# A change to a kernel

A Trainium2 kernel in raw Bass. Each change is traced through the code before it is run; then its result is given, and at the end why.

## The inputs

From the reference program:

~~~python
D_MODEL = 2048
BATCH = 1
SEQ = 256
DEPTH = 1
GMLP_CHUNK = 128
GMLP_GROUPS = 4
GMLP_GROUP_DIM = 128
GMLP_WIDTH = GMLP_GROUPS * GMLP_GROUP_DIM
DN_HEADS = 8
DN_HEAD_DIM = 128
DN_WIDTH = DN_HEADS * DN_HEAD_DIM
DN_CONV = 4
DN_CHUNK = 64
XA_HEADS = 4
XA_HEAD_DIM = 128
XA_WIDTH = XA_HEADS * XA_HEAD_DIM
N_MEM = 256
MIX_WIDTH = GMLP_WIDTH + DN_WIDTH + XA_WIDTH
EPS = 1e-6
SEG_WIDTHS = (GMLP_WIDTH, GMLP_WIDTH, GMLP_WIDTH,
              DN_WIDTH, DN_WIDTH, DN_WIDTH, DN_WIDTH, DN_HEADS, DN_HEADS,
              XA_WIDTH, XA_WIDTH)
IN_WIDTH = sum(SEG_WIDTHS)
SPLIT_POINTS = tuple(sum(SEG_WIDTHS[:i + 1]) for i in range(len(SEG_WIDTHS) - 1))
CHUNK = 64
Q_BLOCK = 2 * CHUNK
HEAD_DIM = 128
SB_HEADS = 8
FOX_HEADS = 8
SB_WIDTH = SB_HEADS * HEAD_DIM
FOX_WIDTH = FOX_HEADS * HEAD_DIM
IN_SPLITS = [SB_WIDTH, SB_WIDTH, SB_WIDTH,
             FOX_WIDTH, FOX_WIDTH, FOX_WIDTH,
             FOX_HEADS,
             D_MODEL, D_MODEL]
PEER_HEADS = 8
def setup_inputs(seed=0):
    out = dict(first_inputs(seed))
    for name, value in second_inputs(seed + 1).items():
        if name != "x":
            out[name + "_2"] = value
    return out
def setup_inputs(seed=0):
    import zlib
    import numpy as np
    out = dict(_drawn_inputs(seed))
    spreads = {}
    factors = {'mem_norm_g': 4.917,
     'norm_mix_gain_2': 2.681,
     'norm_final_gain_2': 7.358,
     'norm_ffn_gain_2': 4.768}
    for name, (base, spread) in spreads.items():
        noise = np.random.default_rng([zlib.crc32(name.encode()), seed]).standard_normal(out[name].shape)
        drawn = base * np.exp(spread * noise) if base else spread * noise
        out[name] = __import__('jax').numpy.asarray(drawn.astype(out[name].dtype))
    for name, factor in factors.items():
        out[name] = (out[name] * factor).astype(out[name].dtype)
    return out
~~~

## The kernel

This version passes the check below. Parts that the changes do not touch are left out, as marked.

~~~python
import concourse.bass as bass
from concourse import mybir
from concourse.alu_op_type import AluOpType as ALU
from contextlib import ExitStack
F32 = mybir.dt.float32
F32R = mybir.dt.float32r
U32 = mybir.dt.uint32
BF16 = mybir.dt.bfloat16
ACT = mybir.ActivationFunctionType
AX = mybir.AxisListType.X
P = 128
D = 2048
KT = D // P
S = 256
TT = S // P
EPS = 1e-6
SCALE = float(P) ** -0.5
# ... lines 18 to 20 left out
XA_HEADS = 4
GROUPS = 4
CHUNK = 64
CHUNKS = S // CHUNK
LEVELS = 6
TAPS = 4
TOPK = 16
RING = 4
HALF = KT // 2
ONEHOTS = 16
# ... lines 31 to 36 left out
U_KV = 0
U_IN = U_KV + KV_UNITS
# ... lines 39 to 46 left out
IDENT, ONES, TRI_LE, TRI_LT, TRI_GT, C64_LE, C64_GT, IOTA, LEVEL0 = range(9)
NCONST = LEVEL0 + LEVELS
# ... lines 49 to 52 left out
def shape_constants():
# ... lines 54 to 56 left out
    rows = [a == b, a >= 0 * b, a <= b, a < b, a > b, same & (a <= b), same & (a > b), 0 * a + b]
    for lev in range(LEVELS):
# ... lines 59 to 84 left out
def program(nc, ap, out, g_dram):
    ctx = ExitStack()
    with ctx:
        base = [16512]
        def at(name, shape, off, dt=F32):
            return nc.alloc_sbuf_tensor_at(name, shape, dt, offset=off)
# ... lines 91 to 95 left out
        def sem(name):
            return ctx.enter_context(nc.semaphore(name))
        K = 1024
        raw = at("raw", [P, RING, KT, P], take(32 * K))
        X = at("X", [P, KT, S], take(16 * K))
        o_T = take(16 * K)
        T16 = at("T16", [P, KT, S], o_T)
        o_hi, o_lo = take(16 * K), take(16 * K)
# ... lines 104 to 109 left out
        cst = at("cst", [P, NCONST, P], take(NCONST * 512))
        gains = at("gains", [P, 6, KT], take(6 * KT * 4))
        cw = at("cw", [P, 24, TAPS], take(24 * TAPS * 4))
        wab_hi = at("wab_hi", [P, KT, 24], take(KT * 24 * 4), F32R)
        wab_lo = at("wab_lo", [P, KT, 24], take(KT * 24 * 4), F32R)
        small = at("small", [P, 48], take(192))
        rstd = at("rstd", [P, S], take(S * 4))
        o_A = base[0]
        assert all((o - o_whi) % 1024 == 1024 - 64 for o in (o_T, o_hi, o_lo, o_A))
        A = lambda k: o_A + int(k * K)
        def c(n):
            return cst[:, n, :]
        ab_bias, a_log, f_bias, eps = small[:, 16:32], small[:, 32:40], small[:, 40:48], small[:, 9:10]
        ident = c(IDENT)
        ones = c(ONES)
        mixed = at("mixed", [P, KT, S], A(0))
        qkv = at("qkv", [P, 24, S], A(16))
        cq = at("cq", [P, XA_HEADS, S], A(40))
        gv = at("gv", [P, GROUPS, S], A(44))
# ... lines 129 to 135 stand in the diff
        mem_lo = at("mem_lo", [P, KT, S], A(48), F32R)
        wab = at("wab", [P, KT, 24], A(64.5))
        rstd_x = at("rstd_x", [P, S], A(66))
# ... lines 139 to 151 left out
        vt = at("vt", [P, GROUPS, TT, P], o_T)
        vsq = at("vsq", [P, GROUPS, S], o_T + 4 * K)
        mean = at("mean", [P, S], o_T + 8 * K)
        wst = at("wst", [P, GROUPS, P], o_T + 10 * K)
# ... lines 156 to 167 stand in the diff
        odn = at("odn", [P, 8, S], o_lo)
# ... lines 169 to 175 stand in the diff
        gbt = at("gbt", [P, TT, 2, 8], sm + 128)
# ... lines 177 to 184 stand in the diff
        decay = at("decay", [P, 8], sm + 832 + 2 * K)
        qk_sq = at("qk_sq", [P, 8, S], o_T)
        qk_rs = at("qk_rs", [P, 8, S], o_T + 8 * K)
        qa = at("qa", [P, 8, S], o_T)
# ... lines 189 to 231 left out
        banks = ctx.enter_context(nc.psum_tensor("banks", [P, 8, 512], F32))
        unit_ps = banks[:, 0:2, :]
        ps = banks[:, 2:8, :]
        psf = ps.rearrange("p b n -> p (b n)")
# ... lines 236 to 240 left out
        ps_a = banks[:, 4:8, :].rearrange("p b n -> p (b n)")
        ps_b = banks[:, 0:4, :].rearrange("p b n -> p (b n)")
        raw_in = [sem(f"raw_in{r}") for r in range(RING)]
        hi_ready, lo_ready, pe_half = sem("hi_ready"), sem("lo_ready"), sem("pe_half")
        evac = [sem("evac0"), sem("evac1")]
# ... lines 246 to 250 left out
        conv_used, beat = sem("conv_used"), sem("beat")
        signals = {}
        def sg(name):
            if name not in signals:
                signals[name] = sem(name)
            return signals[name]
# ... lines 257 to 259 left out
        GH = HEADS // 2
        SCORES = GH * 3 * P
        at_banks = [psf[:, g * SCORES:(g + 1) * SCORES] for g in range(2)]
# ... lines 263 to 270 stand in the diff
        block = ctx.enter_context(nc.Block())
        @block.sync
        def _(sp):
# ... lines 274 to 276 left out
            def load(src, u0, i, j):
# ... lines 278 to 281 left out
                sp.dma_start(raw[:, j, :, :].rearrange("p k m -> p (k m)"),
                             src[bass.ds(n, 1)].rearrange("a p n -> p (a n)")).then_inc(raw_in[j], 16)
# ... lines 284 to 317 left out
        def _(pool):
            def lower(u0, u1):
                with pool.Fori(u0 // RING, u1 // RING) as i:
                    for j in range(RING):
                        for h in range(2):
                            s = (2 * j + h) % 4
                            pool.wait_ge(hi_ready, i * 8 + (2 * j + h + 1))
                            pool.tensor_tensor(wlo[:, s, :, :], raw[:, j, h * HALF:(h + 1) * HALF, :],
                                               whi[:, s, :, :].bitcast(F32), ALU.subtract).then_inc(lo_ready, 1)
# ... lines 327 to 333 stand in the diff
            step = Chain(act, a_chain)
            def conv_half(i, u0, d, h):
                j = d % RING
                if h == 0:
                    act.wait_ge(raw_in[j], i * 16 + 16 * ((u0 + d) // RING + 1))
                lead = i * 8 + (2 * (u0 + d) + h - 3)
                if not (isinstance(i, int) and lead <= 0):
                    act.wait_ge(pe_half, lead)
                act.activation(whi[:, (2 * j + h) % 4, :, :], raw[:, j, h * HALF:(h + 1) * HALF, :],
                               ACT.Copy).then_inc(hi_ready, 1)
            def conv_unit(i, u0, d):
                for h in range(2):
                    conv_half(i, u0, d, h)
            def segment(u0, n, body=None, first=False, after=None):
                def run(i):
                    for j in range(RING):
                        if u0 + j + 1 < U_END or not isinstance(i, int):
                            conv_unit(i, u0, j + 1)
                        if body:
                            body(i, j, u0)
                        if after and j in after:
                            after[j]()
                if after is not None:
                    assert n == RING
                    return run(0)
                if body and not first:
                    return evicted_segment(u0, n, body)
                if first:
                    run(0)
                with act.Fori(1 if first else 0, n // RING) as i:
                    run(i)
# ... lines 365 to 444 left out
            cz = mixed[:, 12:16, :]
# ... lines 446 to 452 left out
            act.activation(gbt[:, :, 1, :], gbt[:, :, 1, :], ACT.Sigmoid).then_inc(sg("beta"), 1)
# ... lines 454 to 460 left out
            def centred_squares():
                act.wait_ge(sg("ln_centred"), 1)
                act.activation(vsq[:], gv[:], ACT.Square).then_inc(sg("ln_sq"), 1)
            segment(U_IN + 24, 4, into(mixed[:, 8:12, :], ACT.Silu), after={1: centred_squares})
            def exp_sums():
                act.wait_ge(sg("gcol_in"), 1)
                act.activation(ecol[:], gcol[:], ACT.Exp).then_inc(sg("ecol"), 1)
            def layer_std():
                act.wait_ge(sg("ln_sqsum"), 1)
                rsqrt_of(rstd[:], psf[:, 1536:1536 + S], GROUPS * P).then_inc(sg("ln_std"), 1)
# ... lines 471 to 523 stand in the diff
                rsqrt_of(odn_rs[:, :, cols], scan_ss.rearrange("p (h n) -> p h n", h=8), P).then_inc(sg("odn_rs"), 1)
            for cch in range(CHUNKS):
                pr = slice(CHUNK * (cch % 2), CHUNK * (cch % 2) + CHUNK)
# ... lines 527 to 567 left out
            def forget_weights(g, t):
                act.wait_ge(sg("fx_max"), g + 1)
                for n in range(t * GH, (t + 1) * GH):
                    src = za_g[g][:, n * P:(n + 1) * P] if n < GH else za_g[g][:, GH * P + (n - GH) * S:GH * P + (n - GH + 1) * S]
                    col = slice(2 * GH * g + n, 2 * GH * g + n + 1)
# ... lines 573 to 685 left out
        def _(dve):
# ... lines 687 to 714 left out
            def normed_unit(u0, u, dst, by, scale=None):
# ... lines 716 to 719 left out
                else:
                    ins = dve.scalar_tensor_tensor(dst, src, scale, by[:], ALU.mult, ALU.mult)
                ins.then_inc(evac[u % 2], 1)
            def segment(u0, n, body):
                with dve.Fori(0, n // RING) as i:
                    for j in range(RING):
                        dve.wait_ge(pe_half, i * 8 + (2 * (u0 + j) + 2))
                        body(i, j).then_inc(evac[j % 2], 1)
            def blk(t, i, j):
                return t[:, bass.ds(i * RING + j, 1), :]
            def into(dst, scale=None):
                def body(i, j):
                    src = unit_ps[:, j % 2:j % 2 + 1, 0:S]
# ... lines 733 to 736 left out
            def tile_sum(dst, src, done=None):
                ins = dve.tensor_reduce(dst, src.rearrange("p k n -> p n k"), AX, ALU.add)
# ... lines 739 to 776 left out
            f3 = lambda t: t[:].rearrange("p a n -> p (a n)")
# ... lines 778 to 783 left out
            dve.scalar_tensor_tensor(g_, g_, -1.0, decay[:].unsqueeze(1).broadcast_to([P, TT, 8]), ALU.mult, ALU.mult).then_inc(sg("g_col"), 1)
            dve.wait_ge(sg("xa_exp"), 8)
            step(dve.reciprocal(rs[:, 0:8], rs[:, 0:8]))
            dve.tensor_tensor(xa_p[:], xa_p[:], rs[:, 0:8].unsqueeze(2).broadcast_to([P, 8, S]), ALU.mult).then_inc(sg("xa_norm"), 1)
# ... lines 788 to 790 left out
            dve.tensor_tensor(mixed[:, 12:16, :].rearrange("p h n -> p (h n)"), psf[:, 0:1024],
                              mixed[:, 12:16, :].rearrange("p h n -> p (h n)"), ALU.mult).then_inc(sg("xa_done"), 1)
            dve.wait_ge(sg("ln_sum"), 1)
            step(dve.tensor_scalar(mean[:], psf[:, 1024:1024 + S], 1.0 / (GROUPS * P), None, ALU.mult))
            dve.tensor_tensor(gv[:], gv[:], mean[:].unsqueeze(1).broadcast_to([P, GROUPS, S]), ALU.subtract).then_inc(sg("ln_centred"), 1)
            dve.wait_ge(tab_ld, 32)
            dve.tensor_tensor(wst[:], wst[:], c(TRI_LE).unsqueeze(1).broadcast_to([P, GROUPS, P]), ALU.mult).then_inc(sg("ws_masked"), 1)
            dve.wait_ge(sg("gsum_mm"), 1)
# ... lines 799 to 888 stand in the diff
                dve.wait_ge(sg("odn_rs"), cch + 1)
                step(dve.scalar_tensor_tensor(o, o, small[:, 0:1], odn_rs[:, :, cols], ALU.mult, ALU.mult))
                dve.tensor_tensor(gate, gate, o, ALU.mult).then_inc(sg("mixed_done"), 1)
            dve.wait_ge(sg("egl"), 1)
# ... lines 893 to 898 stand in the diff
                dve.tensor_copy(vn[cch % 2][pr, 0:4, :].rearrange("p h n -> p (h n)"), val[cch // 2][pr, 0:512]).then_inc(sg("vnew"), 1)
                for h4 in range(0, 8, 4) if cch < CHUNKS - 1 else ():
                    dve.wait_ge(sg("ds_mm"), 2 * cch + h4 // 4 + 1)
# ... lines 902 to 905 left out
                    for h in range(h4, h4 + 4):
                        ins = dve.scalar_tensor_tensor(st[(cch + 1) % 2][:, h, :], st[cch % 2][:, h, :], egl[:, h, cch:cch + 1],
                                                       scan_ds[:, h * P:(h + 1) * P], ALU.mult, ALU.add)
                    ins.then_inc(sg("state"), 1)
                dve.wait_ge(sg("o_mm"), cch + 1)
                dve.tensor_copy(odn[:, :, cch * CHUNK:(cch + 1) * CHUNK], scan_o.rearrange("p (h n) -> p h n", h=8)).then_inc(sg("o_out"), 1)
# ... lines 912 to 1212 left out
        def _(pe):
            def mm(o, lhsT, rhs, start=True, stop=True, **k):
                return nc.tensor.matmul(o, lhsT, rhs, start=start, stop=stop, **k)
# ... lines 1216 to 1271 left out
            def unit(u, hi=xhi, lo=xlo, fresh=None, between=None):
                unit_body(u - u % 2, u % 2, hi, lo, u // 2, False, fresh, between)
            def segment(u0, n, paired=False, hi=xhi, lo=xlo, fresh=None, between=None):
                for j in range(2):
                    unit_body(u0, j, hi, lo, u0 // 2, paired, fresh if j == 0 or paired else None, between if j == 0 else None, j == 1 and u0 + 1 in PAUSED)
                with pe.Fori(1, n // 2) as i:
                    for j in range(2):
                        unit_body(i * 2 + u0, j, hi, lo, i + u0 // 2, paired)
# ... lines 1280 to 1297 left out
            def tr(o, i, idn=None):
                return nc.tensor.transpose(o, i, ident if idn is None else idn)
# ... lines 1300 to 1353 left out
            pe.wait_ge(evac[0], (U_IN + 20) // 2)
            pe.wait_ge(evac[1], (U_IN + 20) // 2)
# ... lines 1356 to 1365 left out
            for t in range(TT):
                for x, m in enumerate((C64_LE, C64_GT)):
                    z = mm(psf[:, 768 + (2 * t + x) * 8:768 + (2 * t + x + 1) * 8], c(m), gbt[:, t, 0, :])
            z.then_inc(sg("gsum_mm"), 1)
            pe.wait_ge(sg("ln_sq"), 1)
# ... lines 1371 to 1447 stand in the diff
                        pe.wait_ge(sg("inv_upd"), lev * 4 + (g - 1))
                    for n in range(4 * g, 4 * g + 4):
                        mm(pq(g)[0][:, (n % 4) * P:(n % 4 + 1) * P], qt[:, n, :], xt[:, n, :])
# ... lines 1451 to 1459 stand in the diff
                mm(bank[rows], zeros[:, 0:rows.stop - rows.start], zeros, True, False)
# ... lines 1461 to 1466 stand in the diff
                        clear(val[t][:, b * 512:(b + 1) * 512], rows_)
            for t, rows_ in ((1, halves[1]), (1, halves[0]), (0, halves[1]), (0, halves[0])):
                first_chunk = t == 0 and rows_ == halves[0]
# ... lines 1470 to 1476 stand in the diff
                    pe.wait_ge(sg("odn_rs"), cch)
                mm(scan_ss, ones, odn_sq[:, :, cch * CHUNK:(cch + 1) * CHUNK]).then_inc(sg("odn_ss"), 1)
            pe.wait_ge(sg("q_decayed"), 1)
            o = lambda h: scan_o[:, h * CHUNK:(h + 1) * CHUNK]
            for cch in range(CHUNKS):
                t, po = cch // 2, CHUNK * (cch % 2)
                pr = slice(po, po + CHUNK)
                if cch:
                    for h in range(8):
                        if h % 4 == 0:
                            pe.wait_ge(sg("state"), 2 * (cch - 1) + h // 4 + 1)
                        z = mm(val[t][pr, h * P:(h + 1) * P], kcd[:, 2 * h + t, pr], st[cch % 2][:, h, :], False, last(h))
                    z.then_inc(sg("vnew_mm"), 1)
# ... lines 1490 to 1496 stand in the diff
                if cch < CHUNKS - 1:
                    for h in range(8):
                        z = mm(scan_ds[:, h * P:(h + 1) * P], kd[:, 2 * h + t, :], vn[cch % 2][:, h, :])
# ... lines 1500 to 1522 left out
            def values_by_token(v, g):
                for n in range(2 * GH):
                    z = tr(at_banks[g][:, n * P:(n + 1) * P], v[:, GH * g + n // 2, (n % 2) * P:(n % 2 + 1) * P])
                z.then_inc(sg("vt_mm"), 1)
# ... lines 1527 to 1533 left out
            def logits(g):
                b = at_banks[g]
                for h in range(GH):
                    for t, o, n in ((0, b[:, h * P:(h + 1) * P], P), (1, b[:, GH * P + h * S:GH * P + (h + 1) * S], S)):
                        sl = slice(t * P, (t + 1) * P)
# ... lines 1539 to 1550 left out
            def units(u0, u1):
                for u in range(u0, u1):
                    unit(U_IN2 + u)
# ... lines 1554 to 1661 left out
def kernel(**inputs):
# ... lines 1663 to 1665 left out
    def units(w):
        k, n = w.shape
        return w.reshape(k // P, P, n // P, P).transpose(2, 1, 0, 3).reshape(n // P, P, k)
# ... lines 1669 to 1676 left out
    u, v, z, dq, dk, dv, dz, da, db, cq, cz = (seg(i) for i in range(11))
    w2 = x["w_in_2"][0]
    cuts2 = np.cumsum([0] + [1024] * 6 + [8, 2048, 2048])
    qa, ka, va, qb, kb, vb, fl, ga, gb = (w2[:, cuts2[i]:cuts2[i + 1]] for i in range(9))
# ... lines 1681 to 1684 left out
    small = np.stack([x["dn_dt_bias"][0], np.zeros(8, np.float32), x["dn_a_log"][0], x["b_forget_2"][0]])
    arrays = {
        "mem": features(x["mem"][0]),
        "x": features(x["x"][0]),
# ... lines 1689 to 1695 stand in the diff
        "gmlp_ln": np.concatenate([column(x["gmlp_ln_g"][0]), column(x["gmlp_ln_b"][0])], 1),
        "ws": x["gmlp_ws"][0].transpose(2, 0, 1),
# ... lines 1698 to 1704 stand in the diff
        "w_out2": units(x["w_out_2"][0]),
        "w_q": units(x["w_query_2"][0]),
        "w_exp": np.concatenate([(up if kind == "up" else down)[e] for kind, e in ORDER]),
# ... lines 1708 to 1712 left out
    g_dram = nc.dram_tensor("gates", (16, P, P * 16), F32, kind="Internal").ap()
# ... lines 1714 to 1717 left out
~~~

## The check

Each version is built for the chip and then run in the instruction-level simulator with its race detector on. The run must end, and the outputs must be finite and agree with the reference within bounds. A version can fail by a data race, a semaphore race, a deadlock, NaN or inf, wrong values, a read of memory that it has not written, or a refusal by the build. The simulator fills memory that was never written with NaN and refuses most reads of bytes that still belong to an earlier tile.

## Change 1, to the kernel above

~~~diff
--- before.py
+++ after.py
@@ -129,7 +129,6 @@
         gz = at("gz", [P, GROUPS, S], A(48))
         mk = at("mk", [P, XA_HEADS, S], A(20))
         mvt = at("mvt", [P, TT, XA_HEADS, P], A(56))
-        ycv = at("ycv", [P, 2, S], A(62.25))
         mem_in = at("mem_in", [P, KT, S], A(16))
         mem_sq = at("mem_sq", [P, KT, S], A(0))
         mem_hi = at("mem_hi", [P, KT, S], A(32), F32R)
@@ -156,12 +155,13 @@
         bs_rows = at("bs_rows", [P, GROUPS, P], o_T + 12 * K)
         kbg = at("kbg", [P, 16, P], o_hi)
         kd = at("kd", [P, 16, P], o_hi + 8 * K)
-        at_ = at("at_", [P, 16, P], o_lo)
+        at_ = at("at_", [P, 16, P], o_T)
         ait = at("ait", [P, 16, P], o_lo + 8 * K)
-        pt = at("pt", [P, 16, P], o_T)
+        pt = at("pt", [P, 16, P], o_lo)
         qt = at("qt", [P, 16, P], o_T + 8 * K)
         dec = at("dec", [P, 16, P], A(40))
-        xt = at("xt", [P, 16, P], A(56))
+        xt = at("xt", [P, 16, P], A(40))
+        lev_a = at("lev_a", [P, 16, P], A(56))
         expr = at("expr", [P, 8, S], A(48))
         st = [at("st0", [P, 8, P], A(48)), at("st1", [P, 8, P], A(56))]
         vn = [at("vn0", [P, 8, P], A(52)), at("vn1", [P, 8, P], A(60))]
@@ -169,7 +169,7 @@
         odn_sq = at("odn_sq", [P, 8, S], o_T)
         odn_rs = at("odn_rs", [P, 8, S], A(40))
         vb = at("vb", [P, 16, P], A(32))
-        kcd = at("kcd", [P, 16, P], A(24))
+        kcd = at("kcd", [P, 16, P], A(16))
         sm = A(64.5)
         nx = at("nx", [P, 16], sm)
         rs = at("rs", [P, 16], sm + 64)
@@ -177,8 +177,9 @@
         gcol = at("gcol", [P, TT, 2, 8], sm + 256)
         ecol = at("ecol", [P, TT, 2, 8], sm + 384)
         bex = at("bex", [P, TT, 8], sm + 512)
-        gc8 = at("gc8", [8, S], sm + 640)
-        bt8 = at("bt8", [8, S], sm + 640 + K)
+        gc8 = at("gc8", [8, S], A(52))
+        bt8 = at("bt8", [8, S], A(53))
+        ycv = at("ycv", [P, 2, S], sm + 640)
         ab16 = at("ab16", [16, S], sm + 640)
         egl = at("egl", [P, 8, CHUNKS], sm + 640 + 2 * K)
         splus = at("splus", [P, TT, 8], sm + 768 + 2 * K)
@@ -263,8 +264,10 @@
         FORGET = 5 * 512
         za_g = [za[:].rearrange("p h n -> p (h n)")[:, g * SCORES:(g + 1) * SCORES] for g in range(2)]
         zb_g = [zb[:].rearrange("p h n -> p (h n)")[:, g * SCORES:(g + 1) * SCORES] for g in range(2)]
-        val = (banks[:, 6:8, :].rearrange("p b n -> p (b n)"), banks[:, 0:2, :].rearrange("p b n -> p (b n)"))
-        scan_o, scan_ds, scan_ss = banks[:, 2, :], banks[:, 3:5, :].rearrange("p b n -> p (b n)"), banks[:, 5, :]
+        val = (banks[:, 2:4, :].rearrange("p b n -> p (b n)"), banks[:, 4:6, :].rearrange("p b n -> p (b n)"))
+        scan_o, scan_ds, scan_ss = banks[:, 6, :], banks[:, 0:2, :].rearrange("p b n -> p (b n)"), banks[:, 7, :]
+        pair_ps = (banks[:, 6:8, :].rearrange("p b n -> p (b n)"), scan_ds)
+        row_dram = [g_dram[0, n:n + 1, :] for n in range(2)]
         def pq(g):
             two = banks[:, 6:8, :] if g % 2 == 0 else banks[:, 0:2, :]
             return two[:, 0, :], two[:, 1, :]
@@ -327,7 +330,7 @@
             lower(0, U_OUT)
             pool.wait_ge(sg("exp_row"), 1)
             pool.wait_ge(sg("qk"), 1)
-            pool.tensor_tensor(qkv[:, 0:8, :], qkv[:, 0:8, :], expr[:], ALU.mult).then_inc(sg("q_decayed"), 1)
+            pool.tensor_tensor(qkv[:, 8:16, :], qkv[:, 8:16, :], expr[:], ALU.mult).then_inc(sg("q_decayed"), 1)
             lower(U_OUT, U_END)
         @block.scalar
         def _(act):
@@ -471,53 +474,58 @@
             def head_squares(w):
                 if w == 0:
                     act.wait_ge(sg("sgu"), 1)
+                act.wait_ge(conv_used, 8 * w + 8)
                 act.activation(qk_sq[:], qkv[:, 8 * w:8 * w + 8, :], ACT.Square).then_inc(sg("qk_sq"), 1)
             def head_norms(w):
                 act.wait_ge(sg("qk_ss"), w + 1)
                 if w:
                     act.wait_ge(sg("qk_scaled"), w)
                 rsqrt_of(qk_rs[:].rearrange("p h n -> p (h n)"), ps_a, 1).then_inc(sg("qk_rs"), 1)
-            def conv_quad(i, after={}):
-                for j in range(RING):
-                    conv_unit(i, U_IN + 28, j + 1)
-                    if i or j:
-                        n = i * RING + j - 1
-                        act.wait_ge(evac[n % 2], (U_IN + 28 + n) // 2 + 1)
-                        act.activation(qkv[:, bass.ds(i * RING + (j - 1), 1), :], ycv[:, (j + 1) % 2:(j + 1) % 2 + 1, :], ACT.Silu
-                                       ).then_inc(conv_used, 1)
-                    if j in after:
-                        after[j]()
-            conv_quad(0, {1: layer_std, 2: exp_sums})
-            conv_quad(1)
-            conv_quad(2)
-            conv_quad(3, {1: lambda: head_squares(0)})
-            conv_quad(4, {1: lambda: head_norms(0), 2: lambda: head_squares(1)})
-            conv_quad(5, {2: lambda: head_norms(1)})
+            def store_rows():
+                for n, rows in enumerate((gc8, bt8)):
+                    act.dma_start(row_dram[n].rearrange("a (h n) -> (a h) n", h=8), rows[:]).then_inc(sg("rows_out"), 16)
+            def load_rows():
+                act.wait_ge(sg("rows_out"), 2 * 16)
+                act.wait_ge(sg("v_t"), 1)
+                for n, rows in enumerate((dec, lev_a)):
+                    act.dma_start(rows[:].rearrange("p a n -> p (a n)"), row_dram[n].broadcast_to([P, 8 * S])).then_inc(sg("rows_in"), 16)
+            def exp_rows():
+                act.wait_ge(sg("rows_in"), 2 * 16)
+                act.wait_ge(sg("gmlp_gated"), 1)
+                act.activation(expr[:].rearrange("p h n -> p (h n)"), dec[:].rearrange("p a n -> p (a n)"), ACT.Exp).then_inc(sg("exp_row"), 1)
+            def exp_differences():
+                act.wait_ge(sg("dec_arg"), 2)
+                act.activation(dec[:], dec[:], ACT.Exp).then_inc(sg("dec_exp"), 1)
+            beside = {2: (layer_std,), 3: (exp_sums, store_rows), 9: (load_rows,), 11: (lambda: head_squares(0),),
+                      14: (lambda: head_norms(0), exp_rows), 16: (lambda: head_squares(1),),
+                      17: (lambda: head_norms(1), exp_differences)}
+            for n in range(24):
+                conv_unit(0, U_IN + 28, n + 1)
+                if n:
+                    act.wait_ge(evac[(n - 1) % 2], (U_IN + 28 + n - 1) // 2 + 1)
+                    act.activation(qkv[:, n - 1, :], ycv[:, (n - 1) % 2, :], ACT.Silu).then_inc(conv_used, 1)
+                for work in beside.get(n, ()):
+                    work()
             act.wait_ge(evac[1], U_OUT // 2)
             act.activation(qkv[:, 23, :], ycv[:, 1, :], ACT.Silu).then_inc(conv_used, 1)
-            act.wait_ge(sg("dec_arg"), 16)
-            act.activation(expr[:].rearrange("p h n -> p (h n)"), ps_a, ACT.Exp).then_inc(sg("exp_row"), 1)
-            act.activation(dec[:], dec[:], ACT.Exp).then_inc(sg("dec_exp"), 1)
-            act.wait_ge(sg("k_t"), 1)
-            act.wait_ge(sg("kbg"), 2)
-            for n in range(16):
-                h, t = n // 2, n % 2
-                act.activation(kd[:, n, :], ps_b[:, n * P:(n + 1) * P], ACT.Copy, scale=ecol[:, t, 1, h:h + 1]).then_inc(sg("kd"), 1)
-            act.wait_ge(sg("v_dt"), 1)
-            for n in range(16):
-                h, t = n // 2, n % 2
-                act.activation(vb[:, n, :], ps_b[:, n * P:(n + 1) * P], ACT.Copy, scale=gbt[:, t, 1, h:h + 1]).then_inc(sg("vb"), 1)
             for g in range(4):
                 act.wait_ge(sg("inv_p0"), g + 1)
                 act.activation(pt[:, 4 * g:4 * g + 4, :].rearrange("p a n -> p (a n)"), ps[:, g, :], ACT.Copy
                                ).then_inc(sg("inv_upd"), 1)
+            act.wait_ge(sg("qk_out"), 2)
             with act.Fori(1, LEVELS) as lev:
                 for g in range(4):
                     act.wait_ge(sg("inv_x"), lev * 4 + (g - 3))
                     act.activation(xt[:, 4 * g:4 * g + 4, :].rearrange("p a n -> p (a n)"), ps[:, g, :], ACT.Copy
                                    ).then_inc(sg("inv_xc"), 1)
-            act.wait_ge(sg("kcd_mm"), 1)
-            act.activation(kcd[:].rearrange("p a n -> p (a n)"), psf[:, 0:2048], ACT.Copy, scale=-1.0).then_inc(sg("kcd"), 1)
+            act.wait_ge(sg("k_t"), 1)
+            for n in range(16):
+                h, t = n // 2, n % 2
+                act.activation(kd[:, n, :], psf[:, n * P:(n + 1) * P], ACT.Copy, scale=ecol[:, t, 1, h:h + 1]).then_inc(sg("kd"), 1)
+            act.wait_ge(sg("v_dt"), 1)
+            for n in range(16):
+                h, t = n // 2, n % 2
+                act.activation(vb[:, n, :], psf[:, n * P:(n + 1) * P], ACT.Copy, scale=gbt[:, t, 1, h:h + 1]).then_inc(sg("vb"), 1)
             def odn_norm(cch):
                 cols = slice(cch * CHUNK, (cch + 1) * CHUNK)
                 act.wait_ge(sg("odn_ss"), cch + 1)
@@ -799,90 +807,101 @@
             step(dve.tensor_copy(gc8[:], psf[0:8, 512:512 + S]))
             step(dve.tensor_copy(bt8[:], psf[0:8, 256:512]))
             dve.tensor_copy(gcol[:].rearrange("p a b h -> p (a b h)"), psf[:, 768:800]).then_inc(sg("gcol_in"), 1)
-            def conv(i):
-                for j in range(RING):
-                    ps_ = unit_ps[:, j % 2, :]
-                    w = lambda k: cw[:, bass.ds(i * RING + j, 1), k:k + 1].rearrange("p a k -> p (a k)")
-                    y = ycv[:, j % 2, :]
-                    if j >= 2 or i:
-                        dve.wait_ge(conv_used, i * 4 + (j - 1))
-                    dve.wait_ge(pe_half, i * 8 + (2 * (U_IN + 28 + j) + 2))
-                    step(dve.tensor_scalar(y, ps_[:, 0:S], w(TAPS - 1), None, ALU.mult))
-                    for late in range(1, TAPS):
-                        ins = dve.scalar_tensor_tensor(y[:, late:], ps_[:, 0:S - late], w(TAPS - 1 - late), y[:, late:], ALU.mult, ALU.add)
-                        if late < TAPS - 1:
-                            step(ins)
-                        else:
-                            ins.then_inc(evac[j % 2], 1)
+            def conv(n):
+                ps_ = unit_ps[:, n % 2, :]
+                w = lambda k: cw[:, n, k:k + 1]
+                y = ycv[:, n % 2, :]
+                if n >= 2:
+                    dve.wait_ge(conv_used, n - 1)
+                dve.wait_ge(pe_half, 2 * (U_IN + 28 + n) + 2)
+                step(dve.tensor_scalar(y, ps_[:, 0:S], w(TAPS - 1), None, ALU.mult))
+                for late in range(1, TAPS):
+                    ins = dve.scalar_tensor_tensor(y[:, late:], ps_[:, 0:S - late], w(TAPS - 1 - late), y[:, late:], ALU.mult, ALU.add)
+                    if late < TAPS - 1:
+                        step(ins)
+                    else:
+                        ins.then_inc(evac[n % 2], 1)
             def scale_heads(w):
                 t = qkv[:, 8 * w:8 * w + 8, :]
                 dve.wait_ge(sg("qk_rs"), w + 1)
-                dve.scalar_tensor_tensor(t, qk_rs[:], (SCALE, 1.0)[w], t, ALU.mult, ALU.mult).then_inc(sg("qk_scaled"), 1)
-            conv(0)
-            dve.wait_ge(sg("ecol"), 1)
-            step(dve.tensor_tensor(bex[:], gbt[:, :, 1, :], ecol[:, :, 0, :], ALU.mult))
-            dve.wait_ge(sg("ln_std"), 1)
-            step(dve.tensor_tensor(gv[:], gv[:], rstd[:].unsqueeze(1).broadcast_to([P, GROUPS, S]), ALU.mult))
-            for g in range(GROUPS):
-                ins = dve.tensor_scalar(gv[:, g, :], gv[:, g, :], small[:, 1 + g:2 + g], small[:, 5 + g:6 + g], ALU.mult, ALU.add)
-            ins.then_inc(sg("ln_out"), 1)
-            conv(1)
-            dve.wait_ge(sg("v_t"), 1)
-            dve.tensor_copy(vt[:].rearrange("p g a n -> p (g a n)"), psf[:, 2048:3072]).then_inc(sg("v_tc"), 1)
-            conv(2)
-            dve.wait_ge(sg("sgu"), 1)
-            oa = mixed[:, 0:4, :].rearrange("p g n -> p (g n)")
-            spatial = psf[:, 1024:2048].rearrange("p (g a n) -> p g a n", g=GROUPS, a=TT)
-            step(dve.tensor_tensor(spatial, spatial, bs_rows[:].unsqueeze(2).broadcast_to([P, GROUPS, TT, P]), ALU.add))
-            dve.tensor_tensor(oa, psf[:, 1024:2048], oa, ALU.mult).then_inc(sg("gmlp_out"), 1)
-            dve.wait_ge(sg("gmlp_out"), 1)
-            step(dve.tensor_tensor(oa, oa, gz[:].rearrange("p g n -> p (g n)"), ALU.mult))
-            conv(3)
-            conv(4)
-            scale_heads(0)
-            conv(5)
-            scale_heads(1)
+                dve.scalar_tensor_tensor(t, qk_rs[:], (1.0, SCALE)[w], t, ALU.mult, ALU.mult).then_inc(sg("qk_scaled"), 1)
             v4 = lambda t: t[:].rearrange("p (h a) n -> p h a n", a=2)
-            pk = ps_b.rearrange("p (h a n) -> p h a n", h=8, a=2)
-            dve.wait_ge(sg("row_bc"), 1)
-            for h in range(8):
-                for t in range(TT):
-                    dve.tensor_scalar(dec[:, 2 * h + t, :], ps_a[:, h * S + t * P:h * S + (t + 1) * P],
-                                      gcol[:, t, 0, h:h + 1], 0.0, ALU.subtract, ALU.min).then_inc(sg("dec_arg"), 1)
-            dve.wait_ge(sg("k_t"), 1)
-            for t in range(TT):
-                dve.tensor_tensor(v4(kbg)[:, :, t, :], pk[:, :, t, :], bex[:, t, :].unsqueeze(2).broadcast_to([P, 8, P]), ALU.mult).then_inc(sg("kbg"), 1)
-            dve.wait_ge(sg("dec_exp"), 1)
-            step(dve.tensor_tensor(dec[:], dec[:], c(C64_LE).unsqueeze(1).broadcast_to([P, 16, P]), ALU.mult))
-            dve.wait_ge(sg("kk"), 1)
-            dve.tensor_tensor(f3(at_), ps_a, f3(dec), ALU.mult).then_inc(sg("kk_out"), 1)
-            dve.wait_ge(sg("qk"), 1)
-            dve.tensor_tensor(f3(ait), ps_a, f3(dec), ALU.mult).then_inc(sg("qk_out"), 1)
-            dve.wait_ge(sg("exp_row"), 1)
-            dve.tensor_copy(egl[:], expr[:].rearrange("p h (c n) -> p h c n", n=CHUNK)[:, :, :, CHUNK - 1]).then_inc(sg("egl"), 1)
-            dve.wait_ge(sg("beta_bc"), 1)
-            dve.wait_ge(sg("kk_out"), 1)
             four = lambda t, g: t[:, 4 * g:4 * g + 4, :]
             flat4 = lambda t, g: four(t, g).rearrange("p a n -> p (a n)")
-            for g in range(4):
-                step(dve.tensor_tensor(flat4(at_, g), ps_b[:, g * 512:(g + 1) * 512], flat4(at_, g), ALU.mult))
-                step(dve.tensor_tensor(four(dec, g), four(at_, g), c(LEVEL0).unsqueeze(1).broadcast_to([P, 4, P]), ALU.mult))
-                dve.tensor_tensor(four(qt, g), ident.unsqueeze(1).broadcast_to([P, 4, P]), four(dec, g), ALU.subtract).then_inc(sg("inv_q0"), 1)
-            dve.wait_ge(sg("inv_q0"), 4)
-            for g in range(4):
-                dve.tensor_tensor(four(dec, g), four(at_, g), c(LEVEL0 + 1).unsqueeze(1).broadcast_to([P, 4, P]), ALU.mult).then_inc(sg("inv_a"), 1)
-            def level(lev, last=False):
-                if not last:
-                    for g in range(4):
-                        m = cst[:, bass.ds(lev + (LEVEL0 + 1), 1), :].broadcast_to([P, 4, P])
-                        dve.wait_ge(sg("inv_x"), lev * 4 + (g - 3))
-                        dve.tensor_tensor(four(dec, g), four(at_, g), m, ALU.mult).then_inc(sg("inv_a"), 1)
+            def layer_norm_out():
+                dve.wait_ge(sg("ecol"), 1)
+                step(dve.tensor_tensor(bex[:], gbt[:, :, 1, :], ecol[:, :, 0, :], ALU.mult))
+                dve.wait_ge(sg("ln_std"), 1)
+                step(dve.tensor_tensor(gv[:], gv[:], rstd[:].unsqueeze(1).broadcast_to([P, GROUPS, S]), ALU.mult))
+                for g in range(GROUPS):
+                    ins = dve.tensor_scalar(gv[:, g, :], gv[:, g, :], small[:, 1 + g:2 + g], small[:, 5 + g:6 + g], ALU.mult, ALU.add)
+                ins.then_inc(sg("ln_out"), 1)
+            def values_by_token():
+                dve.wait_ge(sg("v_t"), 1)
+                dve.tensor_copy(vt[:].rearrange("p g a n -> p (g a n)"), psf[:, 2048:3072]).then_inc(sg("v_tc"), 1)
+            def spatial_gating():
+                dve.wait_ge(sg("sgu"), 1)
+                oa = mixed[:, 0:4, :].rearrange("p g n -> p (g n)")
+                spatial = psf[:, 0:1024].rearrange("p (g a n) -> p g a n", g=GROUPS, a=TT)
+                step(dve.tensor_tensor(spatial, spatial, bs_rows[:].unsqueeze(2).broadcast_to([P, GROUPS, TT, P]), ALU.add))
+                step(dve.tensor_tensor(oa, psf[:, 0:1024], oa, ALU.mult))
+                dve.tensor_tensor(oa, oa, gz[:].rearrange("p g n -> p (g n)"), ALU.mult).then_inc(sg("gmlp_gated"), 1)
+            def decay_differences():
+                col = lambda t: gcol[:, t, 0, :].unsqueeze(2).broadcast_to([P, 8, P])
+                dve.wait_ge(sg("exp_row"), 1)
+                for t in range(TT):
+                    step(dve.tensor_tensor(v4(dec)[:, :, t, :], v4(dec)[:, :, t, :], col(t), ALU.min))
+                for t in range(TT):
+                    dve.tensor_tensor(v4(dec)[:, :, t, :], v4(dec)[:, :, t, :], col(t), ALU.subtract).then_inc(sg("dec_arg"), 1)
+            def chunk_ends():
+                dve.tensor_copy(egl[:], expr[:].rearrange("p h (c n) -> p h c n", n=CHUNK)[:, :, :, CHUNK - 1]).then_inc(sg("egl"), 1)
+            def decay_mask():
+                dve.wait_ge(sg("dec_exp"), 1)
+                step(dve.tensor_tensor(dec[:], dec[:], c(C64_LE).unsqueeze(1).broadcast_to([P, 16, P]), ALU.mult))
+            def decay_beta():
+                step(dve.tensor_tensor(lev_a[:], lev_a[:], dec[:], ALU.mult))
+            def key_products():
+                dve.wait_ge(sg("kk"), 1)
+                step(dve.tensor_tensor(f3(at_), ps_a, f3(lev_a), ALU.mult))
+                step(dve.tensor_tensor(lev_a[:], at_[:], c(LEVEL0).unsqueeze(1).broadcast_to([P, 16, P]), ALU.mult))
+            def first_inverse():
+                for g in range(4):
+                    dve.tensor_tensor(four(qt, g), ident.unsqueeze(1).broadcast_to([P, 4, P]), four(lev_a, g), ALU.subtract).then_inc(sg("inv_q0"), 1)
+                dve.wait_ge(sg("inv_q0"), 4)
+                for g in range(4):
+                    dve.tensor_tensor(four(lev_a, g), four(at_, g), c(LEVEL0 + 1).unsqueeze(1).broadcast_to([P, 4, P]), ALU.mult).then_inc(sg("inv_a"), 1)
+            beside = {3: (layer_norm_out,), 7: (values_by_token,), 10: (spatial_gating,), 15: (decay_differences,),
+                      16: (lambda: scale_heads(0),), 17: (chunk_ends,), 18: (lambda: scale_heads(1), decay_mask),
+                      19: (decay_beta,), 20: (key_products,), 21: (first_inverse,)}
+            for n in range(24):
+                conv(n)
+                for work in beside.get(n, ()):
+                    work()
+            dve.wait_ge(sg("qk"), 1)
+            for t in range(2):
+                dve.tensor_tensor(f3(ait)[:, t * 1024:(t + 1) * 1024], pair_ps[t], f3(dec)[:, t * 1024:(t + 1) * 1024], ALU.mult
+                                  ).then_inc(sg("qk_out"), 1)
+            def level(lev):
+                for g in range(4):
+                    m = cst[:, bass.ds(lev + (LEVEL0 + 1), 1), :].broadcast_to([P, 4, P])
+                    dve.wait_ge(sg("inv_x"), lev * 4 + (g - 3))
+                    dve.tensor_tensor(four(lev_a, g), four(at_, g), m, ALU.mult).then_inc(sg("inv_a"), 1)
                 for g in range(4):
                     dve.wait_ge(sg("inv_pq"), lev * 4 + (g - 3))
                     step(dve.tensor_tensor(flat4(pt, g), flat4(pt, g), pq(g)[0], ALU.subtract))
                     dve.tensor_tensor(flat4(qt, g), flat4(qt, g), pq(g)[1], ALU.subtract).then_inc(sg("inv_upd"), 1)
+            def last_update(g):
+                dve.wait_ge(sg("inv_pq"), 4 * (LEVELS - 2) + g + 1)
+                dve.tensor_tensor(flat4(qt, g), flat4(qt, g), pq(g)[1], ALU.subtract).then_inc(sg("inv_upd"), 1)
             step.loop(1, LEVELS - 1, 4, level)
-            level(LEVELS - 1, last=True)
+            last_update(0)
+            last_update(1)
+            dve.wait_ge(sg("k_t"), 1)
+            pk = psf[:, 0:2048].rearrange("p (h a n) -> p h a n", h=8, a=2)
+            for t in range(TT):
+                dve.tensor_tensor(v4(kbg)[:, :, t, :], pk[:, :, t, :], bex[:, t, :].unsqueeze(2).broadcast_to([P, 8, P]), ALU.mult).then_inc(sg("kbg"), 1)
+            last_update(2)
+            last_update(3)
             def finish(cch):
                 cols = slice(cch * CHUNK, (cch + 1) * CHUNK)
                 o, gate = odn[:, :, cols], mixed[:, 4:12, cols]
@@ -893,6 +912,9 @@
             dve.wait_ge(sg("q_decayed"), 1)
             dve.memset(vn[0][CHUNK:P], 0.0).then_inc(sg("vn_zero"), 1)
             dve.memset(vn[1][0:CHUNK], 0.0).then_inc(sg("vn_zero"), 1)
+            dve.wait_ge(sg("kcd_mm"), 1)
+            for t in range(2):
+                dve.tensor_scalar(f3(kcd)[:, t * 1024:(t + 1) * 1024], pair_ps[t], -1.0, None, ALU.mult).then_inc(sg("kcd"), 1)
             for cch in range(CHUNKS):
                 pr = slice(CHUNK * (cch % 2), CHUNK * (cch % 2) + CHUNK)
                 dve.wait_ge(sg("vnew_mm"), cch + 1)
@@ -1371,77 +1393,61 @@
             for g in range(GROUPS):
                 z = mm(psf[:, 1536:1536 + S], ones, vsq[:, g, :], g == 0, g == GROUPS - 1)
             z.then_inc(sg("ln_sqsum"), 1)
-            segment(U_IN + 28, 8)
-            pe.wait_ge(sg("ln_out"), 1)
-            for g in range(GROUPS):
-                for t in range(TT):
-                    z = tr(psf[:, 2048 + (2 * g + t) * P:2048 + (2 * g + t + 1) * P], gv[:, g, t * P:(t + 1) * P])
-            z.then_inc(sg("v_t"), 1)
-            segment(U_IN + 36, 4)
-            pe.wait_ge(sg("v_tc"), 1)
-            pe.wait_ge(sg("ws_masked"), 1)
-            for g in range(GROUPS):
-                for t in range(TT):
-                    o = psf[:, 1024 + (2 * g + t) * P:1024 + (2 * g + t + 1) * P]
-                    z = mm(o, vt[:, g, t, :], wst[:, g, :])
-            z.then_inc(sg("sgu"), 1)
+            def values_by_token_first():
+                pe.wait_ge(sg("ln_out"), 1)
+                for g in range(GROUPS):
+                    for t in range(TT):
+                        z = tr(psf[:, 2048 + (2 * g + t) * P:2048 + (2 * g + t + 1) * P], gv[:, g, t * P:(t + 1) * P])
+                z.then_inc(sg("v_t"), 1)
+            def spatial_products():
+                pe.wait_ge(sg("v_tc"), 1)
+                pe.wait_ge(sg("ws_masked"), 1)
+                for g in range(GROUPS):
+                    for t in range(TT):
+                        z = mm(psf[:, (2 * g + t) * P:(2 * g + t + 1) * P], vt[:, g, t, :], wst[:, g, :])
+                z.then_inc(sg("sgu"), 1)
             def head_sums(w):
+                if w:
+                    pe.wait_ge(sg("qk_rs"), w)
                 pe.wait_ge(sg("qk_sq"), w + 1)
                 for h in range(8):
                     z = mm(ps_a[:, h * S:(h + 1) * S], ones, qk_sq[:, h, :])
                 z.then_inc(sg("qk_ss"), 1)
-            segment(U_IN + 40, 4)
-            pe.wait_ge(sg("gmlp_out"), 1)
-            head_sums(0)
-            segment(U_IN + 44, 4)
-            pe.wait_ge(sg("qk_rs"), 1)
-            head_sums(1)
-            segment(U_IN + 48, 4)
-            def rows(dst, src, done):
-                for h in range(8):
-                    z = mm(dst[:, h * S:(h + 1) * S], ident[0:8, h:h + 1].to_broadcast([8, P]), src[:, :])
-                z.then_inc(done, 1)
-            pe.wait_ge(sg("gcol_in"), 1)
-            pe.wait_ge(sg("qk_rs"), 2)
-            rows(ps_a, gc8, sg("row_bc"))
+            def key_products():
+                pe.wait_ge(sg("qk_rs"), 2)
+                pe.wait_ge(sg("qk_scaled"), 1)
+                for n in range(16):
+                    kk = qkv[:, n // 2, (n % 2) * P:(n % 2 + 1) * P]
+                    z = mm(ps_a[:, n * P:(n + 1) * P], kk, kk)
+                z.then_inc(sg("kk"), 1)
+            between = {7: values_by_token_first, 9: spatial_products, 12: lambda: head_sums(0), 16: lambda: head_sums(1), 19: key_products}
+            for n in range(24):
+                unit(U_IN + 28 + n)
+                if n in between:
+                    between[n]()
+            for g in range(4):
+                pe.wait_ge(sg("inv_q0"), g + 1)
+                for n in range(4 * g, 4 * g + 4):
+                    z = tr(ps[:, g, (n % 4) * P:(n % 4 + 1) * P], qt[:, n, :])
+                z.then_inc(sg("inv_p0"), 1)
             pe.wait_ge(evac[0], U_OUT // 2)
             pe.wait_ge(evac[1], U_OUT // 2)
             pe.wait_ge(sg("qk_scaled"), 2)
             for n in range(16):
-                z = tr(ps_b[:, n * P:(n + 1) * P], qkv[:, 8 + n // 2, (n % 2) * P:(n % 2 + 1) * P])
-            z.then_inc(sg("k_t"), 1)
-            pe.wait_ge(sg("exp_row"), 1)
-            for n in range(16):
-                kk = qkv[:, 8 + n // 2, (n % 2) * P:(n % 2 + 1) * P]
-                z = mm(ps_a[:, n * P:(n + 1) * P], kk, kk)
-            z.then_inc(sg("kk"), 1)
-            pe.wait_ge(sg("kd"), 16)
-            pe.wait_ge(sg("kbg"), 2)
-            pe.wait_ge(conv_used, 24)
-            for n in range(16):
-                z = tr(ps_b[:, n * P:(n + 1) * P], qkv[:, 16 + n // 2, (n % 2) * P:(n % 2 + 1) * P])
-            z.then_inc(sg("v_dt"), 1)
-            pe.wait_ge(sg("kk_out"), 1)
-            for n in range(16):
                 sl = slice((n % 2) * P, (n % 2 + 1) * P)
-                z = mm(ps_a[:, n * P:(n + 1) * P], qkv[:, 8 + n // 2, sl], qkv[:, n // 2, sl])
+                z = mm(pair_ps[n // 8][:, (n % 8) * P:(n % 8 + 1) * P], qkv[:, n // 2, sl], qkv[:, 8 + n // 2, sl])
             z.then_inc(sg("qk"), 1)
-            pe.wait_ge(sg("vb"), 16)
-            rows(ps_b, bt8, sg("beta_bc"))
-            for g in range(4):
-                if g == 0:
-                    pe.wait_ge(sg("inv_q0"), 4)
-                for n in range(4 * g, 4 * g + 4):
-                    z = tr(ps[:, g, (n % 4) * P:(n % 4 + 1) * P], qt[:, n, :])
-                z.then_inc(sg("inv_p0"), 1)
             pe.wait_ge(sg("inv_upd"), 4)
-            with pe.Fori(1, LEVELS) as lev:
+            pe.wait_ge(sg("qk_out"), 2)
+            def level_products(lev):
                 for g in range(4):
                     pe.wait_ge(sg("inv_a"), lev * 4 + (g - 3))
                     pe.wait_ge(sg("inv_upd"), lev * 4 + (g - 3))
                     for n in range(4 * g, 4 * g + 4):
-                        z = mm(ps[:, g, (n % 4) * P:(n % 4 + 1) * P], dec[:, n, :], pt[:, n, :])
+                        z = mm(ps[:, g, (n % 4) * P:(n % 4 + 1) * P], lev_a[:, n, :], pt[:, n, :])
                     z.then_inc(sg("inv_x"), 1)
+            with pe.Fori(1, LEVELS - 1) as lev:
+                level_products(lev)
                 for g in range(4):
                     pe.wait_ge(sg("inv_xc"), lev * 4 + (g - 3))
                     if g >= 2:
@@ -1451,9 +1457,29 @@
                     for n in range(4 * g, 4 * g + 4):
                         z = mm(pq(g)[1][:, (n % 4) * P:(n % 4 + 1) * P], xt[:, n, :], qt[:, n, :])
                     z.then_inc(sg("inv_pq"), 1)
+            def by_token_heads(h0, done):
+                for n in range(16):
+                    z = tr(psf[:, n * P:(n + 1) * P], qkv[:, h0 + n // 2, (n % 2) * P:(n % 2 + 1) * P])
+                z.then_inc(done, 1)
+            last_level = LEVELS - 1
+            level_products(last_level)
+            for g in range(4):
+                pe.wait_ge(sg("inv_xc"), last_level * 4 + (g - 3))
+                if g >= 2:
+                    pe.wait_ge(sg("inv_upd"), last_level * 4 + (g - 1))
+                for n in range(4 * g, 4 * g + 4):
+                    z = mm(pq(g)[1][:, (n % 4) * P:(n % 4 + 1) * P], xt[:, n, :], qt[:, n, :])
+                z.then_inc(sg("inv_pq"), 1)
+                if g == 1:
+                    pe.wait_ge(sg("inv_xc"), last_level * 4)
+                    by_token_heads(0, sg("k_t"))
+            pe.wait_ge(sg("kd"), 16)
+            pe.wait_ge(sg("kbg"), 2)
+            pe.wait_ge(conv_used, 24)
+            by_token_heads(16, sg("v_dt"))
             pe.wait_ge(sg("inv_upd"), LEVELS * 4)
             for n in range(16):
-                z = mm(psf[:, n * P:(n + 1) * P], kbg[:, n, :], qt[:, n, :])
+                z = mm(pair_ps[n // 8][:, (n % 8) * P:(n % 8 + 1) * P], kbg[:, n, :], qt[:, n, :])
             z.then_inc(sg("kcd_mm"), 1)
             def clear(bank, rows=slice(0, P)):
                 zeros = vn[0][CHUNK:CHUNK + 1, 0:2, :].rearrange("p h n -> p (h n)").bitcast(BF16)
@@ -1461,6 +1487,7 @@
             halves = (slice(0, CHUNK), slice(CHUNK, P))
             last = lambda h: h % 4 == 3
             pe.wait_ge(sg("vn_zero"), 2)
+            pe.wait_ge(sg("vb"), 16)
             for t in range(TT):
                 for b in range(2):
                     for rows_ in halves:
@@ -1470,7 +1497,7 @@
                 for h in range(8):
                     z = mm(val[t][rows_, h * P:(h + 1) * P], qt[:, 2 * h + t, rows_], vb[:, 2 * h + t, :], False, first_chunk and last(h))
             z.then_inc(sg("vnew_mm"), 1)
-            pe.wait_ge(sg("kcd"), 1)
+            pe.wait_ge(sg("kcd"), 2)
             def out_sums(cch):
                 pe.wait_ge(sg("odn_sq"), cch + 1)
                 if cch:
@@ -1490,7 +1517,7 @@
                     pe.wait_ge(sg("o_out"), cch)
                     clear(scan_o)
                     for h in range(8):
-                        mm(o(h), st[cch % 2][:, h, :], qkv[:, h, cch * CHUNK:(cch + 1) * CHUNK], False, False)
+                        mm(o(h), st[cch % 2][:, h, :], qkv[:, 8 + h, cch * CHUNK:(cch + 1) * CHUNK], False, False)
                     out_sums(cch - 1)
                 pe.wait_ge(sg("vnew"), cch + 1)
                 pe.wait_ge(sg("vnew_late"), cch + 1)
@@ -1689,7 +1716,7 @@
         "consts": shape_constants(),
         "gains": np.stack([column(x[n].reshape(-1)) for n in
                            ("mem_norm_g", "ln_g", "final_g", "norm_mix_gain_2", "norm_ffn_gain_2", "norm_final_gain_2")], 1),
-        "conv": x["conv_w"][0].reshape(TAPS, 24, P).transpose(2, 1, 0),
+        "conv": x["conv_w"][0].reshape(TAPS, 3, 8, P)[:, [1, 0, 2]].reshape(TAPS, 24, P).transpose(2, 1, 0),
         "w_abf": np.concatenate([da, db, fl], 1).reshape(KT, P, 24).transpose(1, 0, 2),
         "head_rows": np.broadcast_to(small.reshape(1, 32), (P, 32)),
         "dn_g": x["dn_norm_g"][0].reshape(P, 1),
@@ -1698,7 +1725,7 @@
         "bs": np.broadcast_to(x["gmlp_bs"][0].reshape(1, GROUPS, P), (P, GROUPS, P)),
         "sub_keys": x["sub_keys_2"][0].reshape(16, P, P).transpose(2, 0, 1),
         "w_kv": units(x["w_mem_kv"][0]),
-        "w_in": units(np.concatenate([cq, cz, z, u, v, dz, dq, dk, dv], 1)),
+        "w_in": units(np.concatenate([cq, cz, z, u, v, dz, dk, dq, dv], 1)),
         "w_out": units(x["w_out"][0]),
         "w_in2": units(np.concatenate([qa, ka, va, qb, kb, vb, ga, gb], 1)),
         "w_br": br,
~~~

### Trace

1. The diff, hunk by hunk.
   - Layout: `ycv` moves to sm+640. `at_` and `pt` swap (o_T, o_lo). `xt` goes to A(40), on top of `dec`. New `lev_a` is at A(56). `kcd` moves to A(16). `gc8`, `bt8` go to A(52), A(53).
   - PSUM: `val` takes banks 2-5, `scan_o` 6, `scan_ds` 0-1, `scan_ss` 7. `pair_ps` is banks 6-7 and 0-1. `row_dram` is two rows of `g_dram`.
   - Pool: decays `qkv[:, 8:16]`.
   - ACT: unrolled convolutions with `beside`; row DMAs (`rows_out`, `rows_in`); `kd`, `vb` moved after the inverse; the kcd copy removed.
   - DVE: unrolled `conv`, `beside`, `ait` in two halves, `last_update`, `kbg` moved, kcd copy added.
   - PE: `between`, new order, last level peeled, transposes into `psf[:, 0:2048]`.
   - Host: keys before queries in `conv` and `w_in`.

2. Head order. `w_in` now gives dk, dq, dv, and the conv table uses `[:, [1, 0, 2]]`. Keys are 0:8 and queries 8:16. `scale_heads` uses `(1.0, SCALE)`; `qk` uses keys as lhsT and queries as rhs; the pool and `o(h)` use 8+h. `k_t` transposes heads from 0 and `v_dt` from 16. Consistent.

3. Row broadcast. Are `gc8` and `bt8` written before the DMA? Both DVE copies are `step`ped before `gcol_in`; `exp_sums` waits `gcol_in` ahead of `store_rows`. The store is [8,256] into 2048 elements; the wait for 32 covers both DMAs. `load_rows` waits 32 and `v_t`, so `gv` at A(44..48) has been transposed before `dec` (A(40..48)) is filled. `exp_rows` waits 32 on `rows_in` and `gmlp_gated`, so gz at A(48) is free, and gc8/bt8 under `expr` are already stored. Earlier tenants of A(52..54) are partly in left-out lines. Closed as far as printed.

4. Decay arithmetic. Old: min(row − col, 0). New: min(row, col) − col, the same value. `lev_a` holds beta rows, is multiplied by `dec`, then by `ps_a`; formerly kk·dec·beta. Same.

5. Can the interleaving deadlock?
   - n=0..3: conv(3) needs `conv_used` 2, which silu(1) gives at ACT n=2. `layer_norm_out` needs `ln_std` (ACT n=2) and `ecol` (n=3).
   - n=7..10: PE transposes after unit 7, DVE copies after conv(7), PE spatial after unit 9, DVE gating after conv(10).
   - n=11..16: `head_squares(0)` needs sgu and `conv_used` 8; `head_sums(0)` follows unit 12; `head_norms(0)` at ACT 14; `decay_differences` after conv(15) needs `exp_row` from ACT 14. `head_squares(1)` needs 16 silus, and silu(15) is issued at n=16 just before.
   - n=17..21: `qk_scaled` 1 comes from DVE 16, `qk_rs` 2 from ACT 17, `kk` after PE unit 19, consumed after conv(20). Last: ACT's final silu waits evac[1] at 30, unit 59's count with U_OUT = 60 if U_IN is 8.
   No cycle.

6. Scratch at o_T. `qk_rs` (8..16K) covers `bs_rows` at 12K. ACT 14 has waited on evac from conv(13), and DVE ran the stepped gating before conv(11). `at_` covers `qk_sq`: `kk` is issued on PE after `head_sums(1)`, and DVE waits for `kk`. `qt` covers `qk_rs`, read earlier on the same DVE behind several stepped instructions. Closed.

7. `xt` over `dec`: ACT waits `qk_out` 2, both `ait` halves, before the first xt copy. `pt` and `ait` in o_lo are written after `inv_p0` and `qk`, which PE issues after the 24 units; the Trainium skill's TensorE page states that matmuls complete in program order. Closed.

8. Inverse counts. `inv_a` is 4 from `first_inverse`, plus 4 for each of levels 1..4, total 20; the last level waits 17..20. `inv_upd` is 4 from ACT plus 16, so 20. Last level g=2 waits 21 (`last_update(0)`) and g=3 waits 22. `last_update(g)` waits `inv_pq` 17+g. Masks run to LEVEL0+5. `step.loop(1, LEVELS - 1, 4, level)` still has four steps per trip. Closed.

9. Peeled tail. After g=1, PE waits `inv_xc` 20, so banks 2-5 have been copied by ACT, then `by_token_heads(0, sg("k_t"))` writes `psf[:, 0:2048]`, banks 2-5. DVE has issued updates 0 and 1, waits `k_t`, does kbg, then updates 2 and 3. PE proceeds to g=2 without waiting for kbg. No deadlock.

10. Who reads banks 2-5 after `k_t`? ACT: `act.wait_ge(sg("k_t"), 1)`, then sixteen `act.activation(kd[:, n, :], psf[:, n * P:(n + 1) * P], ...)`, four per bank. DVE: `dve.wait_ge(sg("k_t"), 1)`, then two `dve.tensor_tensor(v4(kbg)[:, :, t, :], pk[:, :, t, :], ...)`, with `pk = psf[:, 0:2048]`; each t walks h=0..7, and so all four banks. Does anything order the two readers?
    - In the version before, ACT had `act.wait_ge(sg("k_t"), 1)` followed by `act.wait_ge(sg("kbg"), 2)`. The second line is removed with its block and not put back.
    - DVE waits for no `kd` before kbg; its neighbours wait `inv_pq` 18 and `inv_pq` 19.
    - ACT's preceding wait is `inv_x` 20, which precedes `k_t`.
    - The waits on `kd` 16 and `kbg` 2 sit on PE, before `v_dt`: they order the next PE write, not the two readers.
    So both engines are released by one increment and both read bank 2, all 128 partitions, first.

11. Is a read against a read a fault? The Trainium skill's PSUM page says two engines on one bank and quadrant at once raise `PSUM_COLLISION`, with ScalarE-read against VectorE-read included and colliding readers getting wrong data. Could the destinations explain the old wait instead? kd is at o_hi+8K and kbg at o_hi, 8K each, disjoint. The old wait's only visible purpose was the bank. The suspicion stands. Timing does not rescue it: DVE is idle at `k_t` once updates 0 and 1 are done, and ACT finished its last xt copy before PE could begin the transposes.

12. Remaining places.
    - `v_dt` rewrites banks 2-5 after kd 16, kbg 2 and `conv_used` 24; only ACT reads them. `vb` over the values follows `v_dt`.
    - `kcd_mm` fills pair_ps after `inv_upd` 24; only DVE reads it. `kcd` over the keys follows their transposes.
    - `clear` of val waits `vb` 16. `scan_ds`, `scan_o` and `scan_ss` follow `kcd` 2.
    - vn1 over `lev_a` is zeroed after `inv_pq` waits that follow the last `inv_x`.
    - The `PAUSED` argument that `unit` does not pass lies in left-out code.

13. Weighing. Layout, counts and values close. The unordered ACT and DVE reads of banks 2-5 after `k_t` are the one fault found, and with both waiting on the same increment they overlap on essentially any schedule. The forecast is a PSUM bank conflict between the `kd` and `kbg` reads; the residual doubt is whether the checker flags a read against a read.

Verdict before the run: it fails with a data race (chance of passing: 12 in 100).

### Result

The version failed with a data race.

~~~text
PsumBankConflict: PSUM bank conflict (core 0): Activation READ(banks) and the earlier DVE READ(banks) both use PSUM bank 2, partitions 0-31, and nothing orders them: the earlier instruction is DVE instruction #242 and engine Activation is only synchronized with DVE instructions through #238.
Prior Instruction I-4565 : DVE TensorTensor out=[dt.float32@kbg_93_set+128:[[2048, 128], [256, 8], [1, 128]]] in=[dt.float32@banks_set+1152:[[4096, 128], [256, 8], [1, 128]], dt.float32@bex_117_set+8:[[16, 128], [1, 8], [0, 128]]] op=AluOpType.mult  update:S[kbg]++1
Current Instruction I-1227 : ACT Activation wait:S[k_t]>=1 out=[dt.float32@kd_94_set:[[2048, 128], [1, 128]]] in=[dt.float32@banks_set+1024:[[4096, 128], [1, 128]], 0, dt.float32@ecol_116_set+8:[[32, 128], [1, 1]], 0] func=ActivationFunctionType.Copy  update:S[kd]++1
~~~

## Trying a fix

Step 10 found it: bank 2 of the message is the first bank of `psf`, DVE #242 is the `kbg` multiply for t=1, and the ACT instruction is `kd` for n=0. The dropped `kbg` wait on ACT must return; DVE's sums need no `kd`.

~~~diff
--- before.py
+++ after.py
@@ -520,4 +520,5 @@
                                    ).then_inc(sg("inv_xc"), 1)
             act.wait_ge(sg("k_t"), 1)
+            act.wait_ge(sg("kbg"), 2)
             for n in range(16):
                 h, t = n // 2, n % 2
~~~

Both `kbg` multiplies finish before the first `kd` read, so banks 2-5 have one reader at a time. No cycle arises: `kbg` needs `k_t` and `last_update(1)`, neither of which needs `kd`. The `v_dt` values are read by ACT alone, and `kcd_mm` by DVE alone. The remaining risk is a later fault, hidden by this one, in the rearranged scan or in left-out lines that reuse the scratch or `g_dram`. Chance of passing: 83 in 100.

The patched version passed the check.

The pass confirms that the restored wait closes the reported conflict and that no later fault showed in the simulator; the patched version was not run on a chip. The patch cures the fault: both `kbg` instructions cross banks 2-5, so ACT waits for the second. It gives up any overlap of the two evacuations. What the try calls "DVE's sums" are products, `ALU.mult`. Its "must return" is too strong: by the printed waits, a DVE wait for `kd` 16 before `kbg` would also keep the readers apart without a cycle (not run). PE's `kbg` wait before `v_dt` is now implied by `kd` 16.

## Why change 1 failed

The deciding rule is on the Trainium skill's PSUM page, and the check enforces it: two engines may not access one bank and quadrant at once, ScalarE read against VectorE read included. Before the change, `act.wait_ge(sg("kbg"), 2)` at the head of the `kd` loop kept the readers apart. That page measures a `PSUM_COLLISION` error and mostly wrong data for colliding readers, so a run on a chip would be expected to go wrong where the reads overlap (not run).

The trace in hindsight. The forecast was right. Step 10 decided it, and step 11 gave the rule. The recount agrees with step 8: `inv_a` 20, `inv_upd` 20 before the last updates and 24 after, `inv_pq` 17 to 20, four steps per level trip; and with step 5, `conv_used` 2 for conv(3). The failing run settles the doubt in step 13, since the checker does flag a read against a read. Step 3 rested partly on left-out lines for earlier tenants of A(52..54), step 5 on `U_IN` being 8, and step 12 left `PAUSED` open. The trace named no second fault, and the patched version showed none.

To carry over. When a block that evacuates PSUM is moved, check that the order which each wait at its head gave is still given where it is needed: two engines that access one PSUM bank and quadrant need an order between them, reads against reads included, and a wait on the same semaphore gives them none.
